# A change to a kernel

A Trainium2 kernel in Tile. Each change is traced through the code before it is run; then its result is given, and at the end why.

## The inputs

From the reference program:

~~~python
D_MODEL = 2048
BATCH = 1
SEQ = 256
DEPTH = 1
CHUNK = 64
EPS = 1e-6
SSM_D_INNER = 2048
SSM_HEAD_DIM = 64
SSM_HEADS = SSM_D_INNER // SSM_HEAD_DIM
SSM_GROUPS = 4
SSM_HEADS_PER_GROUP = SSM_HEADS // SSM_GROUPS
SSM_STATE = 128
SSM_CONV = 4
SSD_CHUNK = 64
SSM_CONV_DIM = SSM_D_INNER + 2 * SSM_GROUPS * SSM_STATE
ATTN_HEADS = 16
ATTN_HEAD_DIM = 128
ATTN_D = ATTN_HEADS * ATTN_HEAD_DIM
IDX_HEADS = 16
IDX_HEAD_DIM = 64
TOPK_MAX = 256
ATTN_SCALE = ATTN_HEAD_DIM ** -0.5
IDX_SCALE = (IDX_HEAD_DIM ** -0.5) * (IDX_HEADS ** -0.5)
N_BRANCHES = 2
IN_SPLITS = (
    SSM_D_INNER,
    SSM_CONV_DIM,
    SSM_HEADS,
    ATTN_D,
    ATTN_D,
    ATTN_D,
    ATTN_D,
    IDX_HEADS * IDX_HEAD_DIM,
    IDX_HEAD_DIM,
    IDX_HEADS,
    N_BRANCHES * D_MODEL,
)
D_IN = sum(IN_SPLITS)
BRANCH_IN = SSM_D_INNER + ATTN_D
kernel_name = "hybrid_ssd_dsa_gated_block"
_drawn_inputs = setup_inputs
def setup_inputs(seed: int = 0) -> dict:
    key = jax.random.key(seed)
    ks = jax.random.split(key, 14)
    f32 = jnp.float32
    x = jax.random.normal(ks[0], (BATCH, SEQ, D_MODEL), f32)
    w_in = jax.random.normal(ks[1], (DEPTH, D_MODEL, D_IN), f32) * D_MODEL ** -0.5
    conv_w = jax.random.normal(ks[2], (DEPTH, SSM_CONV, SSM_CONV_DIM), f32) * SSM_CONV ** -0.5
    conv_b = jax.random.normal(ks[3], (DEPTH, SSM_CONV_DIM), f32) * 0.02
    dt0 = jnp.exp(jax.random.uniform(ks[4], (DEPTH, SSM_HEADS), f32, np.log(1e-3), np.log(1e-1)))
    dt_bias = dt0 + jnp.log(-jnp.expm1(-dt0))
    a_log = jnp.log(jax.random.uniform(ks[5], (DEPTH, SSM_HEADS), f32, 1.0, 16.0))
    d_skip = 1.0 + 0.1 * jax.random.normal(ks[6], (DEPTH, SSM_HEADS), f32)
    gn_m = 1.0 + 0.02 * jax.random.normal(ks[7], (DEPTH, SSM_D_INNER), f32)
    gate_bias = 0.02 * jax.random.normal(ks[8], (DEPTH, N_BRANCHES * D_MODEL), f32)
    w_branch = jax.random.normal(ks[9], (DEPTH, BRANCH_IN, D_MODEL), f32) * (BRANCH_IN // N_BRANCHES) ** -0.5
    w_out = jax.random.normal(ks[10], (DEPTH, D_MODEL, D_MODEL), f32) * D_MODEL ** -0.5
    norm_in = 1.0 + 0.02 * jax.random.normal(ks[11], (DEPTH, D_MODEL), f32)
    norm_final = 1.0 + 0.02 * jax.random.normal(ks[12], (D_MODEL,), f32)
    return {"x": x, "w_in": w_in, "conv_w": conv_w, "conv_b": conv_b, "dt_bias": dt_bias,
            "a_log": a_log, "d_skip": d_skip, "gn_m": gn_m, "gate_bias": gate_bias,
            "w_branch": w_branch, "w_out": w_out, "norm_in": norm_in, "norm_final": norm_final}
def setup_inputs(seed=0):
    import zlib
    import numpy as np
    out = dict(_drawn_inputs(seed))
    spreads = {}
    factors = {'conv_b': 13.696,
     'gn_m': 85.09,
     'gate_bias': 8.0,
     'norm_in': 3.484,
     'norm_final': 24.634,
     'd_skip': 49.142}
    for name, (base, spread) in spreads.items():
        noise = np.random.default_rng([zlib.crc32(name.encode()), seed]).standard_normal(out[name].shape)
        drawn = base * np.exp(spread * noise) if base else spread * noise
        out[name] = __import__('jax').numpy.asarray(drawn.astype(out[name].dtype))
    for name, factor in factors.items():
        out[name] = (out[name] * factor).astype(out[name].dtype)
    return out
~~~

## The kernel

This version passes the check below.

~~~python
import numpy as np
from contextlib import ExitStack
import concourse.bacc as bacc
import concourse.bass as bass
import concourse.tile as tile
from concourse import mybir
from concourse.bass_utils import run_bass_kernel_spmd
from concourse.masks import make_identity
from concourse._compat import with_exitstack
F32 = mybir.dt.float32
F32R = mybir.dt.float32r
AF = mybir.ActivationFunctionType
ALU = mybir.AluOpType
PSUM = bass.MemoryType.PSUM
DRAM = bass.MemoryType.DRAM
P = 128
T = 256
D = 2048
KB = 16
EPS = 1e-6
BIG = 3.0e38
TAKEN = -3.4e38
FMAX = 3.4028234663852886e38
ATT_SCALE = 128.0 ** -0.5
Z0, XS0, B0, C0, DT0 = 0, 2048, 4096, 4608, 5120
Q0, K0, V0, G0, QI0, KI0, WI0, GM0, GA0 = 5152, 7200, 9248, 11296, 13344, 14368, 14432, 14448, 16496
PN, PCW, PCB, PGN, PDT, PAL = 0, 16, 112, 136, 152, 153
NPAR = 154
NWARM = 10
PIECES = ((0, 2), (2, 4), (4, 8), (8, 12), (12, 16))
AHEAD = 2
def unit_list():
    us = []
    for g in range(4):
        us.append(("T", "in", 0, (B0 + 128 * g, C0 + 128 * g)))
        for a in range(2):
            c = XS0 + 512 * g + 256 * a
            us.append(("T", "in", 0, (c, c + 128)))
        us.append(("N", "in", 0, Z0 + 512 * g))
    for j in range(4):
        us.append(("T", "in", 0, (QI0 + 256 * j, QI0 + 256 * j + 128)))
    for j in range(4):
        us.append(("N", "in", 0, GM0 + 512 * j))
        us.append(("N", "br", 0, 512 * j))
    for j in range(4):
        us.append(("N", "in", 0, V0 + 512 * j))
    for j in range(8):
        for c in (K0, Q0, G0):
            us.append(("T", "in", 0, (c + 256 * j, c + 256 * j + 128)))
    for j in range(4):
        us.append(("N", "in", 0, GA0 + 512 * j))
    for j in range(4):
        us.append(("N", "br", D, 512 * j))
    for j in range(4):
        us.append(("N", "out", 0, 512 * j))
    return us
UNITS = unit_list()
NCHUNK = sum(2 if u[0] == "T" else 4 for u in UNITS)
@with_exitstack
def block_kernel(ctx, tc, W, w0, xT, xn, par, gbias, dsk, nf, out):
    nc = tc.nc
    mm = nc.tensor.matmul
    const = ctx.enter_context(tc.tile_pool(name="const", bufs=1))
    acts = ctx.enter_context(tc.tile_pool(name="acts", bufs=1))
    wraw = ctx.enter_context(tc.tile_pool(name="wraw", bufs=3))
    whi = ctx.enter_context(tc.tile_pool(name="whi", bufs=3))
    wlo = ctx.enter_context(tc.tile_pool(name="wlo", bufs=3))
    dram = ctx.enter_context(tc.tile_pool(name="dram", bufs=1, space=DRAM))
    pacc = ctx.enter_context(tc.tile_pool(name="pacc", bufs=4, space=PSUM))
    paux = ctx.enter_context(tc.tile_pool(name="paux", bufs=4, space=PSUM))
    def acc_tile(name):
        return pacc.tile([P, 2, T], F32, tag="acc", name=name)
    def aux_tile(shape, name):
        return paux.tile(shape, F32, tag="aux", name=name)
    state = {"unit": 0, "chunk": 0, "done": 0}
    ready = []
    pending = []
    def after(n, fn):
        pending.append((state["done"] + n, fn))
    def tick():
        state["done"] += 1
        while True:
            due = [p for p in pending if p[0] <= state["done"]]
            if not due:
                return
            for p in due:
                pending.remove(p)
                p[1]()
    def w_tiles():
        return (wraw.tile([P, 2048], F32, tag="raw", name="raw"),
                whi.tile([P, 2048], F32R, tag="hi", name="hi"),
                wlo.tile([P, 2048], F32R, tag="lo", name="lo"))
    def split(hi, lo, raw):
        nc.scalar.activation(hi, raw, AF.Copy)
        nc.vector.tensor_sub(lo, raw, hi.bitcast(F32))
    def fetch(hi=None, lo=None):
        i = state["chunk"]
        if i == NCHUNK:
            return
        state["chunk"] += 1
        if hi is None:
            raw, hi, lo = w_tiles()
        else:
            raw = wraw.tile([P, 2048], F32, tag="raw", name="raw")
        nc.sync.dma_start(raw, W[i])
        split(hi, lo, raw)
        ready.append((hi, lo))
    def next_chunk():
        while len(ready) < 1 + AHEAD and state["chunk"] < NCHUNK - 4:
            fetch()
        return ready.pop(0)
    def chunk_t(acc, hi, lo, half, ks, ah, al, lo_last=False):
        hv = hi.rearrange("p (k b c) -> p k b c", k=8, b=2)
        lv = lo.rearrange("p (k b c) -> p k b c", k=8, b=2)
        def one(wv, a, k, cb, first=False, last=False):
            kk = half * 8 + k
            mm(acc[:, cb, :], wv[:, k, cb], a[:, kk, :], start=first and kk == 0 and cb == 0,
               stop=last and kk == KB - 1, skip_group_check=True)
        for part_ks in ([ks] if lo_last else [[k] for k in ks]):
            for k in part_ks:
                for cb in range(2):
                    one(hv, ah, k, cb, first=True)
                    one(hv, al, k, cb)
            for k in part_ks:
                for cb in range(2):
                    one(lv, ah, k, cb, last=True)
    def gemm_t(ah, al):
        assert UNITS[state["unit"]][0] == "T"
        state["unit"] += 1
        acc = acc_tile("acc_t")
        for half in range(2):
            hi, lo = next_chunk()
            chunk_t(acc, hi, lo, half, range(8), ah, al)
            if half == 0:
                tick()
        return acc
    def chunk_n(acc, hi, lo, q, tb, ah, al, c=slice(0, 512)):
        hv = hi.rearrange("p (k c) -> p k c", k=4)
        lv = lo.rearrange("p (k c) -> p k c", k=4)
        ts = slice(tb * P, tb * P + P)
        for k in range(4):
            kk = q * 4 + k
            mm(acc[:, c], ah[:, kk, ts], hv[:, k, c], start=kk == 0, stop=False)
            mm(acc[:, c], al[:, kk, ts], hv[:, k, c], start=False, stop=False)
            mm(acc[:, c], ah[:, kk, ts], lv[:, k, c], start=False, stop=kk == KB - 1)
    def gemm_n(ah, al):
        assert UNITS[state["unit"]][0] == "N"
        state["unit"] += 1
        acc = [pacc.tile([P, 512], F32, tag="acc", name=f"acc_n{tb}") for tb in range(2)]
        for q in range(4):
            hi, lo = next_chunk()
            for tb in range(2):
                chunk_n(acc[tb], hi, lo, q, tb, ah, al)
            if q < 3:
                tick()
        return acc
    part = const.tile([P, NPAR], F32, name="part")
    nc.sync.dma_start(part, par)
    ones = const.tile([P, P], F32, name="ones")
    nc.gpsimd.memset(ones, 1.0)
    warm = const.tile([P, 1], F32, name="warm")
    nc.scalar.activation(warm, ones[:, 0:1], AF.Copy)
    mhalf = const.tile([P, 2], F32, name="mhalf")
    nc.gpsimd.memset(mhalf, -0.5)
    ident = const.tile([P, P], F32, name="ident")
    make_identity(nc, ident)
    xh = acts.tile([P, KB, T], F32R, name="xh")
    xl = acts.tile([P, KB, T], F32R, name="xl")
    xraw = acts.tile([P, KB, T], F32, tag="ya", name="xraw")
    sq = acts.tile([P, KB, T], F32, tag="yb", name="sq")
    xTv = xT.rearrange("p (k t) -> p k t", t=T)
    pw = aux_tile([P, P], "pw")
    for _ in range(NWARM):
        mm(pw, ones, ones, start=True, stop=True)
    acc_start = [acc_tile(f"acc_start{u}") for u in range(2)]
    prn = aux_tile([P, 2], "prn")
    for k0, k1 in PIECES:
        ks = slice(k0, k1)
        if k0 % 8 == 0:
            wt = [w_tiles() for u in range(2)]
        ws = slice(256 * (k0 % 8), 256 * (k0 % 8) + 256 * (k1 - k0))
        nc.sync.dma_start(xraw[:, ks, :], xTv[:, ks, :])
        for u in range(2):
            nc.sync.dma_start(wt[u][0][:, ws], W[2 * u + k0 // 8][:, ws])
        for k in range(k0, k1):
            g = part[:, PN + k:PN + k + 1]
            nc.scalar.activation(xh[:, k, :], xraw[:, k, :], AF.Copy, scale=g)
            nc.vector.scalar_tensor_tensor(xl[:, k, :], xraw[:, k, :], g, xh[:, k, :].bitcast(F32),
                                           ALU.mult, ALU.subtract)
        for u in range(2):
            raw, hi, lo = wt[u]
            split(hi[:, ws], lo[:, ws], raw[:, ws])
        for u in range(2):
            raw, hi, lo = wt[u]
            chunk_t(acc_start[u], hi, lo, k0 // 8, range(k0 % 8, k0 % 8 + k1 - k0), xh, xl, True)
    state["unit"], state["chunk"] = 2, 4
    for k0, k1 in PIECES:
        ks = slice(k0, k1)
        nc.scalar.activation(sq[:, ks, :], xraw[:, ks, :], AF.Square)
        nc.vector.tensor_reduce(xraw[:, k0, :], sq[:, ks, :].rearrange("p k t -> p t k"),
                                axis=mybir.AxisListType.X, op=ALU.add)
    raw, hi, lo = w_tiles()
    nw = KB * 112
    nc.sync.dma_start(raw[:, :nw], w0)
    split(hi[:, :nw], lo[:, :nw], raw[:, :nw])
    fetch()
    for tb in range(2):
        for i, (k0, k1) in enumerate(PIECES):
            mm(prn[:, tb:tb + 1], xraw[:, k0, tb * P:tb * P + P], ones[:, 0:1],
               start=i == 0, stop=i == len(PIECES) - 1)
    rn = const.tile([P, 2], F32, name="rn")
    nc.vector.tensor_scalar(rn, prn, 1.0 / D, EPS, ALU.mult, ALU.add)
    nc.gpsimd.tensor_tensor(rn, rn, mhalf, op=ALU.pow)
    acc0 = aux_tile([P, T], "acc0")
    hv = hi[:, :nw].rearrange("p (k c) -> p k c", c=112)
    lv = lo[:, :nw].rearrange("p (k c) -> p k c", c=112)
    for k in range(KB):
        mm(acc0[:112], hv[:, k, :], xh[:, k, :], start=k == 0, stop=False)
        mm(acc0[:112], hv[:, k, :], xl[:, k, :], start=False, stop=False)
        mm(acc0[:112], lv[:, k, :], xh[:, k, :], start=False, stop=k == KB - 1)
    rbc = const.tile([P, T], F32, name="rbc")
    rbc2 = rbc[:, None, :].to_broadcast([P, 2, T])
    kidx = const.tile([P, T], F32, name="kidx")
    kdw = const.tile([P, T], F32, name="kdw")
    def along_free():
        dg = const.tile([P, T], F32, name="dg")
        prb = aux_tile([P, T], "prb")
        for tb in range(2):
            ts = slice(tb * P, tb * P + P)
            nc.vector.tensor_scalar(dg[:, ts], ident, rn[:, tb:tb + 1], None, ALU.mult)
            mm(prb[:, ts], ones, dg[:, ts], start=True, stop=True)
        nc.vector.tensor_copy(rbc, prb)
        nc.vector.tensor_mul(kidx[:64], acc0[:64], rbc[:64])
        nc.vector.tensor_mul(kdw[64:112], acc0[64:112], rbc[64:112])
        nc.scalar.dma_start(kidx[64:128], kidx[0:64])
    along_free()
    acc_start.append(gemm_t(xh, xl))
    ssm = ExitStack()
    grp = ssm.enter_context(tc.tile_pool(name="grp", bufs=1))
    grp2 = ssm.enter_context(tc.tile_pool(name="grp2", bufs=2))
    tri = const.tile([P, 384], F32, name="tri")
    nc.gpsimd.memset(tri, 1.0)
    for o in (0, 256):
        nc.gpsimd.affine_select(tri[:, o:o + P], tri[:, o:o + P], pattern=[[1, P]],
                                compare_op=ALU.is_ge, fill=0.0, base=0, channel_multiplier=-1)
    dskb = const.tile([P, 32], F32, name="dskb")
    nc.scalar.dma_start(dskb, dsk.partition_broadcast(P))
    nat = const.tile([P, 352], F32, name="nat")
    adr = dram.tile([32, T], F32, name="adr")
    H = slice(64, 96)
    d1 = grp2.tile([P, 6, T], F32, tag="E", name="d1")
    d2 = grp2.tile([P, 6, T], F32, tag="E", name="d2")
    xd, ab, e, s, s2, pl = (d1[:, i, :] for i in range(6))
    m0, dt, al, R, rmask = (d2[:, i, :] for i in range(5))
    an = d2[:, 5, 0:1]
    Z = grp.tile([P, 6, P], F32, tag="yt", name="Z")
    nc.gpsimd.memset(rmask[H], 1.0)
    nc.gpsimd.memset(rmask[H].rearrange("p (c i) -> p c i", i=64)[:, :, 0:1], 0.0)
    nc.vector.tensor_scalar(xd[H], kdw[H], part[H, PDT:PDT + 1], None, ALU.add)
    nc.vector.scalar_tensor_tensor(ab[H], xd[H], -1.0, xd[H], ALU.mult, ALU.max)
    nc.scalar.activation(e[H], ab[H], AF.Exp, scale=-1.0)
    nc.scalar.activation(an[H], part[H, PAL:PAL + 1], AF.Exp)
    nc.vector.tensor_scalar(s2[H], e[H], 2.0, None, ALU.add)
    nc.vector.reciprocal(s2[H], s2[H])
    nc.vector.tensor_mul(s[H], e[H], s2[H])
    nc.vector.tensor_mul(s2[H], s[H], s[H])
    nc.vector.tensor_scalar(pl[H], s2[H], 1.0 / 15.0, None, ALU.mult)
    for n in (13, 11, 9, 7, 5, 3):
        nc.vector.scalar_tensor_tensor(pl[H], pl[H], 1.0 / n, s2[H], ALU.add, ALU.mult)
    nc.vector.scalar_tensor_tensor(pl[H], pl[H], 1.0, s[H], ALU.add, ALU.mult)
    nc.vector.tensor_scalar(m0[H], xd[H], 0.0, None, ALU.max)
    nc.vector.scalar_tensor_tensor(dt[H], pl[H], 2.0, m0[H], ALU.mult, ALU.add)
    nc.vector.tensor_scalar(ab[H], dt[H], an[H], -1.0, ALU.mult, ALU.mult)
    nc.vector.tensor_tensor_scan(al[H], rmask[H], ab[H], 0.0, ALU.mult, ALU.add)
    nc.scalar.dma_start(adr, al[H])
    alv = al[H].rearrange("p (c i) -> p c i", i=64)
    nc.vector.tensor_sub(R[H].rearrange("p (c i) -> p c i", i=64),
                         alv[:, :, 63:64].to_broadcast([32, 4, 64]), alv)
    A1, A2 = al[H, 127:128], al[H, 191:192]
    for zi, o in ((0, 0), (4, P)):
        nc.vector.tensor_scalar(Z[H, zi, :], al[H, o:o + P], -1.0, None, ALU.mult)
    nc.vector.tensor_copy(Z[H, 1, 0:64], R[H, 0:64])
    nc.vector.tensor_copy(Z[H, 1, 64:P], Z[H, 0, 64:P])
    nc.vector.tensor_scalar(Z[H, 2, 0:64], R[H, 0:64], A1, None, ALU.add)
    nc.vector.tensor_copy(Z[H, 2, 64:P], R[H, 64:P])
    nc.vector.tensor_scalar(Z[H, 3, :], Z[H, 2, :], A2, None, ALU.add)
    nc.vector.tensor_copy(Z[H, 5, 0:64], R[H, P:P + 64])
    nc.vector.tensor_copy(Z[H, 5, 64:P], Z[H, 4, 64:P])
    def natural_dt():
        pn = aux_tile([P, 352], "pn")
        for i in range(6):
            nc.tensor.transpose(pn[:, 32 * i:32 * i + 32], Z[H, i, :], ident[H, H])
        for tb in range(2):
            o = 192 + 32 * tb
            nc.tensor.transpose(pn[:, o:o + 32], dt[H, tb * P:tb * P + P], ident[H, H])
            o = 256 + 48 * tb
            nc.tensor.transpose(pn[:, o:o + 48], kdw[64:112, tb * P:tb * P + P], ident[64:112, 64:112])
        nc.vector.tensor_copy(nat[:, 0:256], pn[:, 0:256])
        nc.vector.tensor_scalar(nat[:, 256:352], pn[:, 256:352], 1.0 / 32.0, None, ALU.mult)
    after(2, natural_dt)
    S0 = nat[:, 0:128].rearrange("p (c h) -> p h c", h=32)
    S1 = nat[:, 128:192].rearrange("p (c h) -> p h c", h=32)
    dtn = nat[:, 192:256].rearrange("p (b h) -> p b h", h=32)
    def widx(tb, h):
        o = 256 + 48 * tb + 32 + h
        return nat[:, o:o + 1]
    yh = acts.tile([P, KB, T], F32R, tag="ya", name="yh")
    yl = acts.tile([P, KB, T], F32R, tag="yb", name="yl")
    def conv_silu(acc, blocks, pool, name):
        u = grp.tile([P, 2, T], F32, tag="u", name="u")
        c = grp2.tile([P, 2, T], F32, tag="c", name="c")
        o = pool.tile([P, 2, T], F32, tag=name, name=name)
        nc.vector.tensor_mul(u, acc, rbc2)
        for b, blk in enumerate(blocks):
            wv = [part[:, PCW + 4 * blk + k:PCW + 4 * blk + k + 1] for k in range(4)]
            nc.scalar.activation(c[:, b, :], u[:, b, :], AF.Identity,
                                 bias=part[:, PCB + blk:PCB + blk + 1], scale=wv[3])
            for sh in (1, 2, 3):
                nc.vector.scalar_tensor_tensor(c[:, b, sh:], u[:, b, :T - sh], wv[3 - sh],
                                               c[:, b, sh:], ALU.mult, ALU.add)
        nc.scalar.activation(o, c, AF.Silu)
        return o
    def decay(g, acb, bc):
        pcb = aux_tile([P, 384], "pcb")
        mm(pcb[:, 0:256], bc[:, 0, 0:P], bc[:, 1, :], start=True, stop=False, skip_group_check=True)
        mm(pcb[:, 256:384], bc[:, 0, P:T], bc[:, 1, P:T], start=False, stop=True, skip_group_check=True)
        cbt = grp2.tile([P, 384], F32, tag="cbt", name="cbt")
        nc.vector.tensor_mul(cbt, pcb, tri)
        M = []
        for a in range(2):
            E = grp2.tile([P, 4, 384], F32, tag="E", name="E")
            hs = slice(8 * g + 4 * a, 8 * g + 4 * a + 4)
            as_ = acb[:, 4 * a:4 * a + 4, :]
            nc.vector.tensor_tensor(E[:, :, 0:256].rearrange("p h (c i) -> p h c i", i=64),
                                    as_.rearrange("p h (c i) -> p h c i", i=64),
                                    S0[:, hs, :, None].to_broadcast([P, 4, 4, 64]), op=ALU.add)
            nc.vector.tensor_tensor(E[:, :, 256:384].rearrange("p h (c i) -> p h c i", i=64),
                                    as_[:, :, P:T].rearrange("p h (c i) -> p h c i", i=64),
                                    S1[:, hs, :, None].to_broadcast([P, 4, 2, 64]), op=ALU.add)
            nc.scalar.activation(E, E, AF.Relu, scale=-1.0)
            nc.scalar.activation(E, E, AF.Exp, scale=-1.0)
            nc.vector.tensor_mul(E, E, cbt[:, None, :].to_broadcast([P, 4, 384]))
            M.append(E)
        return M
    def natural_x(g, a, xs, xdt, xD):
        px = aux_tile([P, 2, 4, 64], "px")
        pxf = px.rearrange("p b h c -> p b (h c)")
        for tb in range(2):
            for cb in range(2):
                nc.tensor.transpose(pxf[:, tb, cb * P:cb * P + P], xs[:, cb, tb * P:tb * P + P], ident)
        hs = slice(8 * g + 4 * a, 8 * g + 4 * a + 4)
        ov = slice(256 * a, 256 * a + 256)
        nc.vector.tensor_mul(xdt[:, :, ov].rearrange("p b (h c) -> p b h c", c=64), px,
                             dtn[:, :, hs][:, :, :, None].to_broadcast([P, 2, 4, 64]))
        nc.vector.tensor_mul(xD[:, :, ov].rearrange("p b (h c) -> p b h c", c=64), px,
                             dskb[:, None, hs, None].to_broadcast([P, 2, 4, 64]))
    def mix(M, xdt, xD, sz):
        ss = grp2.tile([P, 2], F32, tag="ss", name="ss")
        yt = grp.tile([P, 2, 512], F32, tag="yt", name="yt")
        for tb in range(2):
            py = aux_tile([P, 512], "py")
            for h in range(8):
                E = M[h // 4][:, h % 4, :]
                hc = slice(64 * h, 64 * h + 64)
                if tb == 0:
                    mm(py[:, hc], E[:, 0:P], xdt[:, 0, hc], start=h == 0, stop=h == 7,
                       skip_group_check=True)
                else:
                    mm(py[:, hc], E[:, P:T], xdt[:, 0, hc], start=h == 0, stop=False,
                       skip_group_check=True)
                    mm(py[:, hc], E[:, T:384], xdt[:, 1, hc], start=False, stop=h == 7,
                       skip_group_check=True)
            nc.vector.tensor_add(yt[:, tb, :], py, xD[:, tb, :])
            nc.vector.tensor_mul(yt[:, tb, :], yt[:, tb, :], sz[:, tb, :])
            nc.scalar.activation(sz[:, tb, :], yt[:, tb, :], AF.Square, accum_out=ss[:, tb:tb + 1])
        nc.gpsimd.tensor_scalar(ss, ss, 1.0 / 512.0, EPS, ALU.mult, ALU.add)
        nc.gpsimd.tensor_tensor(ss, ss, mhalf[:, 0:2], op=ALU.pow)
        for tb in range(2):
            nc.scalar.activation(yt[:, tb, :], yt[:, tb, :], AF.Copy, scale=ss[:, tb:tb + 1])
        return yt
    def transposed_y(g, yt):
        for a in range(2):
            pt = aux_tile([P, 2, T], "pt")
            for cb in range(2):
                for tb in range(2):
                    nc.tensor.transpose(pt[:, cb, tb * P:tb * P + P],
                                        yt[:, tb, 256 * a + cb * P:256 * a + cb * P + P], ident)
            for cb in range(2):
                k = 4 * g + 2 * a + cb
                gn = part[:, PGN + k:PGN + k + 1]
                nc.scalar.activation(yh[:, k, :], pt[:, cb, :], AF.Copy, scale=gn)
                nc.vector.scalar_tensor_tensor(yl[:, k, :], pt[:, cb, :], gn, yh[:, k, :].bitcast(F32),
                                               ALU.mult, ALU.subtract)
    for g in range(4):
        acb = grp.tile([P, 8, T], F32, tag="acb", name="acb")
        nc.scalar.dma_start(acb, adr[8 * g:8 * g + 8, :].partition_broadcast(P))
        acc = acc_start[0] if g == 0 else gemm_t(xh, xl)
        bc = conv_silu(acc, (16 + g, 20 + g), grp, "bc")
        if g > 0:
            tick()
        M = []
        after(3 if g == 0 else 2, lambda g=g, acb=acb, bc=bc, M=M: M.extend(decay(g, acb, bc)))
        xdt = grp.tile([P, 2, 512], F32, tag="xdt", name="xdt")
        xD = grp.tile([P, 2, 512], F32, tag="xD", name="xD")
        for a in range(2):
            early = g == 0
            acc = acc_start[1 + a] if early else gemm_t(xh, xl)
            xs = conv_silu(acc, (4 * g + 2 * a, 4 * g + 2 * a + 1), grp2, "xs")
            after((3 if g == 0 else 4) + a, lambda g=g, a=a, xs=xs, xdt=xdt, xD=xD: natural_x(g, a, xs, xdt, xD))
            if not early:
                tick()
        accz = gemm_n(xh, xl)
        sz = grp.tile([P, 2, 512], F32, tag="sz", name="sz")
        for tb in range(2):
            nc.scalar.activation(sz[:, tb, :], accz[tb], AF.Silu, scale=rn[:, tb:tb + 1])
        def finish(g=g, M=M, xdt=xdt, xD=xD, sz=sz):
            yt = mix(M, xdt, xD, sz)
            after(3, lambda: transposed_y(g, yt))
        after(4 if g == 0 else 2, finish)
        tick()
    mb = const.tile([P, 384], F32, name="mb")
    zero = grp.tile([P, T], F32, tag="u", name="zero")
    nc.gpsimd.memset(zero, 0.0)
    sc = grp.tile([P, 384], F32, tag="bc", name="sc")
    kbh = grp.tile([P, 2, T], F32R, tag="xdt", name="kbh")
    kbl = grp.tile([P, 2, T], F32R, tag="xD", name="kbl")
    for t in (kbh, kbl):
        nc.vector.tensor_copy(t, zero[:, None, :].to_broadcast([P, 2, T]))
    for i in range(2):
        r = slice(64 * i, 64 * i + 64)
        nc.scalar.activation(kbh[r, i, :], kidx[r], AF.Copy)
        nc.vector.tensor_sub(kbl[r, i, :], kidx[r], kbh[r, i, :].bitcast(F32))
    def index_scores(pair, qh, ql):
        cb = pair % 2
        pi = [aux_tile([P, 2, n], f"pi{n}") for n in (P, T)]
        for tb in range(2):
            ts = slice(tb * P, tb * P + P)
            n = (P, T)[tb]
            mm(pi[tb], qh[:, cb, ts], kbh[:, :, :n], start=True, stop=False)
            mm(pi[tb], ql[:, cb, ts], kbh[:, :, :n], start=False, stop=False)
            mm(pi[tb], qh[:, cb, ts], kbl[:, :, :n], start=False, stop=True)
        for tb, c in ((0, slice(0, P)), (1, slice(P, 384))):
            rl = grp2.tile([P, 2, T], F32, tag="xs", name="rl")
            n = (P, T)[tb]
            nc.scalar.activation(rl[:, :, :n], pi[tb], AF.Relu)
            for i in range(2):
                h = 2 * pair + i
                if h == 0:
                    nc.vector.tensor_scalar(sc[:, c], rl[:, i, :n], widx(tb, h), None, ALU.mult)
                else:
                    nc.vector.scalar_tensor_tensor(sc[:, c], rl[:, i, :n], widx(tb, h), sc[:, c],
                                                   ALU.mult, ALU.add)
    for j in range(4):
        acc = gemm_t(xh, xl)
        qi = grp2.tile([P, 2, T], F32, tag="c", name="qi")
        qh = grp2.tile([P, 2, T], F32R, tag="qh", name="qh")
        ql = grp2.tile([P, 2, T], F32R, tag="ql", name="ql")
        nc.vector.tensor_mul(qi, acc, rbc2)
        nc.scalar.activation(qh, qi, AF.Copy)
        nc.vector.tensor_sub(ql, qi, qh.bitcast(F32))
        for i in range(2):
            after(2 + i, lambda pair=2 * j + i, qh=qh, ql=ql: index_scores(pair, qh, ql))
        tick()
    def select():
        hidden = (slice(64, P), slice(P + 192, 384))
        for c in hidden:
            nc.vector.memset(sc[0:64, c], -BIG)
        wk = grp.tile([P, 384], F32, tag="u", name="wk")
        m8 = const.tile([P, 16], F32, name="m8")
        nc.vector.tensor_copy(wk, sc)
        for r in range(8):
            for i, c in enumerate((slice(0, P), slice(P, 384))):
                b8 = m8[:, 8 * i:8 * i + 8]
                nc.vector.max(b8, wk[:, c])
                nc.vector.match_replace(wk[:, c], in_to_replace=b8, in_values=wk[:, c], imm_value=TAKEN)
        nc.vector.tensor_scalar(mb, wk, TAKEN, None, ALU.is_equal)
        nc.vector.scalar_tensor_tensor(mb, sc, FMAX, mb, ALU.is_le, ALU.mult)
        nc.vector.scalar_tensor_tensor(mb, sc, -FMAX, mb, ALU.is_ge, ALU.mult)
        nc.vector.tensor_scalar(mb, mb, -1.0, BIG, ALU.add, ALU.mult)
        for c in hidden:
            nc.vector.memset(mb[0:64, c], -BIG)
    def gates(acc, c0, out_ap):
        gb = tmp.tile([P, 512], F32, tag="gb", name="gb")
        nc.sync.dma_start(gb, gbias[c0:c0 + 512].partition_broadcast(P))
        for tb in range(2):
            nc.vector.scalar_tensor_tensor(out_ap[:, tb, :], acc[tb], rn[:, tb:tb + 1], gb, ALU.mult, ALU.add)
            nc.scalar.activation(out_ap[:, tb, :], out_ap[:, tb, :], AF.Sigmoid)
    for j in range(4):
        js = slice(512 * j, 512 * j + 512)
        acc = gemm_n(xh, xl)
        tick()
        if j == 0:
            assert not pending
            select()
            ssm.close()
            late = ctx.enter_context(tc.tile_pool(name="late", bufs=1))
            big = ctx.enter_context(tc.tile_pool(name="big", bufs=1))
            merged = late.tile([P, 2, D], F32, name="merged")
            phase = ExitStack()
            tmp = phase.enter_context(tc.tile_pool(name="att", bufs=2))
        sg = tmp.tile([P, 2, 512], F32, tag="sg", name="sgm")
        gates(acc, 512 * j, sg)
        acc = gemm_n(yh, yl)
        for tb in range(2):
            nc.vector.tensor_mul(merged[:, tb, js], acc[tb], sg[:, tb, :])
        tick()
    v = big.tile([P, 2, D], F32, tag="big", name="v")
    for j in range(4):
        acc = gemm_n(xh, xl)
        for tb in range(2):
            nc.scalar.activation(v[:, tb, 512 * j:512 * j + 512], acc[tb], AF.Copy, scale=rn[:, tb:tb + 1])
    cs = (slice(0, P), slice(P, 384))
    def attend(kT, qT, hh, le):
        pl = aux_tile([P, 384], "pl")
        mm(pl[:, 0:P], qT[:, hh, 0:P], kT[:, hh, 0:P], start=True, stop=False, skip_group_check=True)
        mm(pl[:, P:384], qT[:, hh, P:T], kT[:, hh, :], start=False, stop=True, skip_group_check=True)
        st = tmp.tile([P, 4], F32, tag="st", name="st")
        for tb, c in enumerate(cs):
            nc.vector.tensor_tensor_reduce(out=le[:, c], in0=pl[:, c], in1=mb[:, c], scale=-ATT_SCALE,
                                           scalar=FMAX, op0=ALU.add, op1=ALU.min,
                                           accum_out=st[:, tb:tb + 1])
        for tb, c in enumerate(cs):
            nc.scalar.activation(le[:, c], le[:, c], AF.Exp, scale=-1.0, bias=st[:, tb:tb + 1],
                                 accum_out=st[:, 2 + tb:3 + tb])
        nc.vector.reciprocal(st[:, 2:4], st[:, 2:4])
        for tb, c in enumerate(cs):
            nc.vector.tensor_scalar(le[:, c], le[:, c], st[:, 2 + tb:3 + tb], None, ALU.mult)
    def flip(les):
        t = tmp.tile([P, 2, 3, P], F32, tag="pT", name="pT", bufs=1)
        lv = les.rearrange("p h (b c) -> p h b c", b=3)
        for i in range(4):
            for j in range(4):
                si, sj = slice(32 * i, 32 * i + 32), slice(32 * j, 32 * j + 32)
                nc.vector.transpose(t[sj, :, :, si], lv[si, :, :, sj])
        return [t[:, hh].rearrange("p b c -> p (b c)") for hh in range(2)]
    def weigh(j, pT, sg):
        po = aux_tile([P, 2, T], "po")
        for hh in range(2):
            c = slice(256 * j + P * hh, 256 * j + P * hh + P)
            mm(po[:, hh, :], v[:, 0, c], pT[hh][:, 0:T], start=hh == 0, stop=False, skip_group_check=True)
            mm(po[:, hh, P:T], v[:, 1, c], pT[hh][:, T:384], start=False, stop=True, skip_group_check=True)
        nc.vector.tensor_mul(sg, po, sg)
        nc.scalar.activation(yh[:, 2 * j:2 * j + 2, :], sg, AF.Copy)
        nc.vector.tensor_sub(yl[:, 2 * j:2 * j + 2, :], sg, yh[:, 2 * j:2 * j + 2, :].bitcast(F32))
    for j in range(8):
        kq = []
        for name in ("kT", "qT"):
            acc = gemm_t(xh, xl)
            t = tmp.tile([P, 2, T], F32, tag=name, name=name)
            nc.vector.tensor_mul(t, acc, rbc2)
            kq.append(t)
            if name == "kT":
                tick()
        pT = []
        def softmax(kq=kq, pT=pT):
            les = tmp.tile([P, 2, 384], F32, tag="le", name="le")
            for hh in range(2):
                attend(*kq, hh, les[:, hh, :])
            pT.extend(flip(les))
        after(2, softmax)
        tick()
        acc = gemm_t(xh, xl)
        sg = tmp.tile([P, 2, T], F32, tag="sg", name="sga")
        nc.vector.tensor_mul(sg, acc, rbc2)
        nc.scalar.activation(sg, sg, AF.Silu)
        after(3, lambda j=j, pT=pT, sg=sg: weigh(j, pT, sg))
        tick()
    for j in range(4):
        acc = gemm_n(xh, xl)
        tick()
        if j == 0:
            assert not pending
            ga = big.tile([P, 2, D], F32, tag="big", name="ga")
        gates(acc, D + 512 * j, ga[:, :, 512 * j:512 * j + 512])
    phase.close()
    tmp = ctx.enter_context(tc.tile_pool(name="fin", bufs=2))
    mh, ml = xh, xl
    def transposed_m(j):
        t = tmp.tile([P, 4, T], F32, tag="mT", name="mT")
        mv = merged.rearrange("p b (k c) -> p b k c", c=P)[:, :, 4 * j:4 * j + 4, :]
        tv = t.rearrange("p k (b t) -> p b k t", b=2)
        for i in range(4):
            for n in range(4):
                si, sn = slice(32 * i, 32 * i + 32), slice(32 * n, 32 * n + 32)
                nc.vector.transpose(tv[sn, :, :, si], mv[si, :, :, sn])
        ks = slice(4 * j, 4 * j + 4)
        nc.scalar.activation(mh[:, ks, :], t, AF.Copy)
        nc.vector.tensor_sub(ml[:, ks, :], t, mh[:, ks, :].bitcast(F32))
    for j in range(4):
        js = slice(512 * j, 512 * j + 512)
        acc = gemm_n(yh, yl)
        for tb in range(2):
            t = tmp.tile([P, 512], F32, tag="mt", name="mt")
            nc.vector.tensor_mul(t, acc[tb], ga[:, tb, js])
            nc.vector.tensor_add(merged[:, tb, js], merged[:, tb, js], t)
        transposed_m(j)
        tick()
    x1 = big.tile([P, 2, D], F32, tag="big", name="x1")
    nfb = tmp.tile([P, D], F32, name="nfb", bufs=1)
    nc.scalar.dma_start(nfb, nf.partition_broadcast(P))
    sf = late.tile([P, 2, 5], F32, name="sf")
    rf = late.tile([P, 2], F32, name="rf")
    xnv = xn.rearrange("p (b d) -> p b d", b=2)
    outv = out.rearrange("(b p) d -> p b d", p=P)
    def residual(acc, c0, c1, tb, xr, part_sum):
        nc.vector.tensor_add(x1[:, tb, c0:c1], acc, xr)
        nc.scalar.activation(xr, x1[:, tb, c0:c1], AF.Square, accum_out=part_sum)
    for j in range(4):
        js = slice(512 * j, 512 * j + 512)
        xr = tmp.tile([P, 2, 512], F32, tag="xr", name="xr")
        nc.scalar.dma_start(xr, xnv[:, :, 512 * j:512 * j + 512])
        if j < 3:
            if j == 2:
                hh = acts.tile([P, 2, 2048], F32R, tag="ya", name="hh")
                ll = acts.tile([P, 2, 2048], F32R, tag="yb", name="ll")
            acc = gemm_n(mh, ml)
            tick()
            for tb in range(2):
                residual(acc[tb], 512 * j, 512 * j + 512, tb, xr[:, tb, :], sf[:, tb, j:j + 1])
                nc.vector.tensor_mul(x1[:, tb, js], x1[:, tb, js], nfb[:, js])
    state["unit"] += 1
    while state["chunk"] < NCHUNK - 2:
        fetch()
    for i in range(2):
        fetch(hh[:, i, :], ll[:, i, :])
    for tb in range(2):
        r = rf[:, tb:tb + 1]
        nc.vector.tensor_reduce(r, sf[:, tb, 0:3], axis=mybir.AxisListType.X, op=ALU.add)
        nc.vector.tensor_scalar(r, r, 1.0 / D, EPS, ALU.mult, ALU.add)
        for i in range(2):
            acc = pacc.tile([P, 512], F32, tag="acc", name="acc_last")
            c = slice(256 * i, 256 * i + 256)
            for q in range(4):
                chunk_n(acc, *ready[q], q, tb, mh, ml, c)
            ps = sf[:, tb, 3 + i:4 + i]
            residual(acc[:, c], 1536 + 256 * i, 1792 + 256 * i, tb, xr[:, tb, c], ps)
            nc.gpsimd.tensor_scalar(r, ps, 1.0 / D, r, ALU.mult, ALU.add)
        nc.gpsimd.tensor_tensor(r, r, mhalf[:, 0:1], op=ALU.pow)
        for i, js in enumerate(slice(512 * i, 512 * i + 512) for i in range(4)):
            o = x1[:, tb, js]
            if i == 3:
                nc.vector.scalar_tensor_tensor(o, o, r, nfb[:, js], ALU.mult, ALU.mult)
            elif i == 1:
                nc.scalar.activation(o, o, AF.Copy, scale=r)
            else:
                nc.vector.tensor_scalar(o, o, r, None, ALU.mult)
            (nc.sync, nc.scalar)[i % 2].dma_start(outv[:, tb, js], o)
    assert state["unit"] == len(UNITS) and state["chunk"] == NCHUNK
def pack_weights(w_in, w_branch, w_out):
    src = {"in": w_in, "br": w_branch, "out": w_out}
    W = np.empty((NCHUNK, P, 2048), np.float32)
    i = 0
    for kind, s, r0, c in UNITS:
        w = src[s]
        if kind == "T":
            v = W[i:i + 2].reshape(2, P, 8, 2, P)
            for b in range(2):
                v[:, :, :, b, :] = w[r0:r0 + D, c[b]:c[b] + P].reshape(2, 8, P, P).transpose(0, 2, 1, 3)
            i += 2
        else:
            v = W[i:i + 4].reshape(4, P, 4, 512)
            v[...] = w[r0:r0 + D, c:c + 512].reshape(4, 4, P, 512).transpose(0, 2, 1, 3)
            i += 4
    return W
def kernel(x, w_in, conv_w, conv_b, dt_bias, a_log, d_skip, gn_m, gate_bias,
           w_branch, w_out, norm_in, norm_final):
    f = lambda a: np.asarray(a)
    x2, win = f(x)[0], f(w_in)[0]
    def cols(a, n):
        return np.ascontiguousarray(a.reshape(n, P).T)
    par = np.zeros((P, NPAR), np.float32)
    par[:, PN:PN + 16] = cols(f(norm_in)[0], 16)
    par[:, PCW:PCW + 96] = f(conv_w)[0].reshape(4, 24, P).transpose(2, 1, 0).reshape(P, 96)
    par[:, PCB:PCB + 24] = cols(f(conv_b)[0], 24)
    par[:, PGN:PGN + 16] = cols(f(gn_m)[0], 16)
    par[64:96, PDT] = f(dt_bias)[0]
    par[64:96, PAL] = f(a_log)[0]
    w0 = np.concatenate([win[:, KI0:KI0 + 64], win[:, DT0:DT0 + 32], win[:, WI0:WI0 + 16]], axis=1)
    arrays = {
        "W": pack_weights(win, f(w_branch)[0], f(w_out)[0]),
        "w0": np.ascontiguousarray(w0.reshape(KB, P, 112).transpose(1, 0, 2)).reshape(P, KB * 112),
        "xT": np.ascontiguousarray(x2.T.reshape(KB, P, T).transpose(1, 0, 2)).reshape(P, KB * T),
        "xn": np.ascontiguousarray(x2.reshape(2, P, D).transpose(1, 0, 2)).reshape(P, 2 * D),
        "par": par,
        "gbias": np.ascontiguousarray(f(gate_bias)[0]),
        "dsk": np.ascontiguousarray(f(d_skip)[0]),
        "nf": np.ascontiguousarray(f(norm_final)),
    }
    nc = bacc.Bacc("TRN2", target_bir_lowering=False, num_devices=1)
    args = [nc.dram_tensor(n, a.shape, F32, kind="ExternalInput").ap() for n, a in arrays.items()]
    args.append(nc.dram_tensor("out", (T, D), F32, kind="ExternalOutput").ap())
    with tile.TileContext(nc) as tc:
        block_kernel(tc, *args)
    r = run_bass_kernel_spmd(nc, [arrays], core_ids=[0])
    return r.results[0]["out"].reshape(1, T, D)
~~~

## The check

Each version is built for the chip and then run in the instruction-level simulator with its race detector on. The run must end, and the outputs must be finite and agree with the reference within bounds. A version can fail by a data race, a semaphore race, a deadlock, NaN or inf, wrong values, a read of memory that it has not written, or a refusal by the build. The simulator fills memory that was never written with NaN and refuses most reads of bytes that still belong to an earlier tile. Tile gives a tile its slot at its first write; tiles of one tag take their slots in the order in which the code first writes them, while other ready work may be reordered; a deadlock over slots is found when the kernel is built.

## Change 1, to the kernel above

~~~diff
--- before.py
+++ after.py
@@ -24,8 +24,8 @@
 ATT_SCALE = 128.0 ** -0.5
 Z0, XS0, B0, C0, DT0 = 0, 2048, 4096, 4608, 5120
 Q0, K0, V0, G0, QI0, KI0, WI0, GM0, GA0 = 5152, 7200, 9248, 11296, 13344, 14368, 14432, 14448, 16496
-PN, PCW, PCB, PGN, PDT, PAL = 0, 16, 112, 136, 152, 153
-NPAR = 154
+PN, PCW, PCB, PGN = 0, 16, 112, 136
+NPAR = 152
 NWARM = 10
 PIECES = ((0, 2), (2, 4), (4, 8), (8, 12), (12, 16))
 AHEAD = 2
@@ -57,7 +57,7 @@
 UNITS = unit_list()
 NCHUNK = sum(2 if u[0] == "T" else 4 for u in UNITS)
 @with_exitstack
-def block_kernel(ctx, tc, W, w0, xT, xn, par, gbias, dsk, nf, out):
+def block_kernel(ctx, tc, W, w0, xT, xn, par, gbias, heads, nf, out):
     nc = tc.nc
     mm = nc.tensor.matmul
     const = ctx.enter_context(tc.tile_pool(name="const", bufs=1))
@@ -156,6 +156,8 @@
         return acc
     part = const.tile([P, NPAR], F32, name="part")
     nc.sync.dma_start(part, par)
+    hp = const.tile([P, 96], F32, name="hp")
+    nc.scalar.dma_start(hp, heads.partition_broadcast(P))
     ones = const.tile([P, P], F32, name="ones")
     nc.gpsimd.memset(ones, 1.0)
     warm = const.tile([P, 1], F32, name="warm")
@@ -231,7 +233,7 @@
             mm(prb[:, ts], ones, dg[:, ts], start=True, stop=True)
         nc.vector.tensor_copy(rbc, prb)
         nc.vector.tensor_mul(kidx[:64], acc0[:64], rbc[:64])
-        nc.vector.tensor_mul(kdw[64:112], acc0[64:112], rbc[64:112])
+        nc.scalar.activation(kdw[64:112], acc0[64:112], AF.Copy)
         nc.scalar.dma_start(kidx[64:128], kidx[0:64])
     along_free()
     acc_start.append(gemm_t(xh, xl))
@@ -243,67 +245,77 @@
     for o in (0, 256):
         nc.gpsimd.affine_select(tri[:, o:o + P], tri[:, o:o + P], pattern=[[1, P]],
                                 compare_op=ALU.is_ge, fill=0.0, base=0, channel_multiplier=-1)
-    dskb = const.tile([P, 32], F32, name="dskb")
-    nc.scalar.dma_start(dskb, dsk.partition_broadcast(P))
-    nat = const.tile([P, 352], F32, name="nat")
+    upto, past, step = (grp.tile([P, P], F32, tag=n, name=n) for n in ("upto", "past", "step"))
+    lo64, hi64 = slice(0, 64), slice(64, P)
+    nc.gpsimd.tensor_copy(upto, tri[:, 0:P])
+    nc.gpsimd.memset(upto[lo64, hi64], 0.0)
+    nc.gpsimd.memset(past, 1.0)
+    nc.gpsimd.affine_select(past, past, pattern=[[-1, P]], compare_op=ALU.is_ge, fill=0.0, base=-1,
+                            channel_multiplier=1)
+    nc.gpsimd.tensor_scalar(step, upto, -1.0, None, ALU.mult)
+    nc.gpsimd.tensor_copy(step[lo64, lo64], past[lo64, lo64])
+    nat = const.tile([P, 6, 32], F32, name="nat")
+    S0 = nat[:, 0:4, :].rearrange("p c h -> p h c")
+    S1 = nat[:, 4:6, :].rearrange("p c h -> p h c")
+    dtn = const.tile([P, 2, 32], F32, name="dtn")
+    wid = const.tile([P, 2, 16], F32, name="wid")
     adr = dram.tile([32, T], F32, name="adr")
-    H = slice(64, 96)
-    d1 = grp2.tile([P, 6, T], F32, tag="E", name="d1")
-    d2 = grp2.tile([P, 6, T], F32, tag="E", name="d2")
-    xd, ab, e, s, s2, pl = (d1[:, i, :] for i in range(6))
-    m0, dt, al, R, rmask = (d2[:, i, :] for i in range(5))
-    an = d2[:, 5, 0:1]
-    Z = grp.tile([P, 6, P], F32, tag="yt", name="Z")
-    nc.gpsimd.memset(rmask[H], 1.0)
-    nc.gpsimd.memset(rmask[H].rearrange("p (c i) -> p c i", i=64)[:, :, 0:1], 0.0)
-    nc.vector.tensor_scalar(xd[H], kdw[H], part[H, PDT:PDT + 1], None, ALU.add)
-    nc.vector.scalar_tensor_tensor(ab[H], xd[H], -1.0, xd[H], ALU.mult, ALU.max)
-    nc.scalar.activation(e[H], ab[H], AF.Exp, scale=-1.0)
-    nc.scalar.activation(an[H], part[H, PAL:PAL + 1], AF.Exp)
-    nc.vector.tensor_scalar(s2[H], e[H], 2.0, None, ALU.add)
-    nc.vector.reciprocal(s2[H], s2[H])
-    nc.vector.tensor_mul(s[H], e[H], s2[H])
-    nc.vector.tensor_mul(s2[H], s[H], s[H])
-    nc.vector.tensor_scalar(pl[H], s2[H], 1.0 / 15.0, None, ALU.mult)
-    for n in (13, 11, 9, 7, 5, 3):
-        nc.vector.scalar_tensor_tensor(pl[H], pl[H], 1.0 / n, s2[H], ALU.add, ALU.mult)
-    nc.vector.scalar_tensor_tensor(pl[H], pl[H], 1.0, s[H], ALU.add, ALU.mult)
-    nc.vector.tensor_scalar(m0[H], xd[H], 0.0, None, ALU.max)
-    nc.vector.scalar_tensor_tensor(dt[H], pl[H], 2.0, m0[H], ALU.mult, ALU.add)
-    nc.vector.tensor_scalar(ab[H], dt[H], an[H], -1.0, ALU.mult, ALU.mult)
-    nc.vector.tensor_tensor_scan(al[H], rmask[H], ab[H], 0.0, ALU.mult, ALU.add)
-    nc.scalar.dma_start(adr, al[H])
-    alv = al[H].rearrange("p (c i) -> p c i", i=64)
-    nc.vector.tensor_sub(R[H].rearrange("p (c i) -> p c i", i=64),
-                         alv[:, :, 63:64].to_broadcast([32, 4, 64]), alv)
-    A1, A2 = al[H, 127:128], al[H, 191:192]
-    for zi, o in ((0, 0), (4, P)):
-        nc.vector.tensor_scalar(Z[H, zi, :], al[H, o:o + P], -1.0, None, ALU.mult)
-    nc.vector.tensor_copy(Z[H, 1, 0:64], R[H, 0:64])
-    nc.vector.tensor_copy(Z[H, 1, 64:P], Z[H, 0, 64:P])
-    nc.vector.tensor_scalar(Z[H, 2, 0:64], R[H, 0:64], A1, None, ALU.add)
-    nc.vector.tensor_copy(Z[H, 2, 64:P], R[H, 64:P])
-    nc.vector.tensor_scalar(Z[H, 3, :], Z[H, 2, :], A2, None, ALU.add)
-    nc.vector.tensor_copy(Z[H, 5, 0:64], R[H, P:P + 64])
-    nc.vector.tensor_copy(Z[H, 5, 64:P], Z[H, 4, 64:P])
-    def natural_dt():
-        pn = aux_tile([P, 352], "pn")
-        for i in range(6):
-            nc.tensor.transpose(pn[:, 32 * i:32 * i + 32], Z[H, i, :], ident[H, H])
-        for tb in range(2):
-            o = 192 + 32 * tb
-            nc.tensor.transpose(pn[:, o:o + 32], dt[H, tb * P:tb * P + P], ident[H, H])
-            o = 256 + 48 * tb
-            nc.tensor.transpose(pn[:, o:o + 48], kdw[64:112, tb * P:tb * P + P], ident[64:112, 64:112])
-        nc.vector.tensor_copy(nat[:, 0:256], pn[:, 0:256])
-        nc.vector.tensor_scalar(nat[:, 256:352], pn[:, 256:352], 1.0 / 32.0, None, ALU.mult)
-    after(2, natural_dt)
-    S0 = nat[:, 0:128].rearrange("p (c h) -> p h c", h=32)
-    S1 = nat[:, 128:192].rearrange("p (c h) -> p h c", h=32)
-    dtn = nat[:, 192:256].rearrange("p (b h) -> p b h", h=32)
+    d1 = grp2.tile([P, 8, 2, 32], F32, tag="E", name="d1")
+    xd, ab, e, s, s2, pl, m0, da = (d1[:, i] for i in range(8))
+    d2 = grp2.tile([P, T + 32], F32, tag="E", name="d2")
+    al, an = d2[0:32, 0:T], d2[:, T:T + 32]
+    def softplus():
+        pn = aux_tile([P, 2, 48], "pn")
+        for tb in range(2):
+            nc.tensor.transpose(pn[:, tb, :], kdw[64:112, tb * P:tb * P + P], ident[64:112, 64:112])
+        for tb in range(2):
+            r = rn[:, tb:tb + 1]
+            nc.vector.scalar_tensor_tensor(xd[:, tb, :], pn[:, tb, 0:32], r, hp[:, 0:32], ALU.mult, ALU.add)
+            nc.vector.tensor_scalar(wid[:, tb, :], pn[:, tb, 32:48], r, 1.0 / 32.0, ALU.mult, ALU.mult)
+        nc.vector.scalar_tensor_tensor(ab, xd, -1.0, xd, ALU.mult, ALU.max)
+        nc.scalar.activation(e, ab, AF.Exp, scale=-1.0)
+        nc.scalar.activation(an, hp[:, 32:64], AF.Exp)
+        nc.vector.tensor_scalar(s2, e, 2.0, None, ALU.add)
+        nc.vector.reciprocal(s2, s2)
+        nc.vector.tensor_mul(s, e, s2)
+        nc.vector.tensor_mul(s2, s, s)
+        nc.vector.tensor_scalar(pl, s2, 1.0 / 15.0, None, ALU.mult)
+        for n in (13, 11, 9, 7, 5, 3):
+            nc.vector.scalar_tensor_tensor(pl, pl, 1.0 / n, s2, ALU.add, ALU.mult)
+        nc.vector.scalar_tensor_tensor(pl, pl, 1.0, s, ALU.add, ALU.mult)
+        nc.vector.tensor_scalar(m0, xd, 0.0, None, ALU.max)
+        nc.vector.scalar_tensor_tensor(dtn, pl, 2.0, m0, ALU.mult, ALU.add)
+        nc.vector.scalar_tensor_tensor(da, dtn, -1.0, an[:, None, :].to_broadcast([P, 2, 32]),
+                                       ALU.mult, ALU.mult)
+    def load_acb(g, acb=None):
+        if acb is None:
+            acb = grp.tile([P, 8, T], F32, tag="acb", name="acb")
+        nc.scalar.dma_start(acb, adr[8 * g:8 * g + 8, :].partition_broadcast(P))
+        return acb
+    first_acb = grp.tile([P, 8, T], F32, tag="acb", name="acb")
+    def sums():
+        pa = aux_tile([32, 2, P], "pa")
+        for tb in range(2):
+            mm(pa[:, tb, :], da[:, tb, :], upto, start=True, stop=True)
+        nc.vector.tensor_copy(al, pa.rearrange("p b t -> p (b t)"))
+        nc.scalar.dma_start(adr, al)
+        load_acb(0, first_acb)
+        pS = aux_tile([P, 6, 32], "pS")
+        mm(pS[:, 0, :], upto, da[:, 0, :], start=True, stop=True)
+        mm(pS[:, 4, :], upto, da[:, 1, :], start=True, stop=True)
+        mm(pS[:, 1, :], step, da[:, 0, :], start=True, stop=True)
+        mm(pS[:, 5, :], step, da[:, 1, :], start=True, stop=True)
+        mm(pS[:, 2, :], past, da[:, 0, :], start=True, stop=True)
+        mm(pS[:, 3, :], past, da[:, 0, :], start=True, stop=False)
+        mm(pS[:, 3, :], ones[lo64, :], da[lo64, 1, :], start=False, stop=True)
+        for c in (0, 4):
+            nc.vector.tensor_scalar(nat[:, c, :], pS[:, c, :], -1.0, None, ALU.mult)
+        nc.vector.tensor_copy(nat[:, 1:4, :], pS[:, 1:4, :])
+        nc.vector.tensor_copy(nat[:, 5, :], pS[:, 5, :])
+    softplus()
+    after(2, sums)
     def widx(tb, h):
-        o = 256 + 48 * tb + 32 + h
-        return nat[:, o:o + 1]
+        return wid[:, tb, h:h + 1]
     yh = acts.tile([P, KB, T], F32R, tag="ya", name="yh")
     yl = acts.tile([P, KB, T], F32R, tag="yb", name="yl")
     def conv_silu(acc, blocks, pool, name):
@@ -353,7 +365,7 @@
         nc.vector.tensor_mul(xdt[:, :, ov].rearrange("p b (h c) -> p b h c", c=64), px,
                              dtn[:, :, hs][:, :, :, None].to_broadcast([P, 2, 4, 64]))
         nc.vector.tensor_mul(xD[:, :, ov].rearrange("p b (h c) -> p b h c", c=64), px,
-                             dskb[:, None, hs, None].to_broadcast([P, 2, 4, 64]))
+                             hp[:, None, 64 + 8 * g + 4 * a:64 + 8 * g + 4 * a + 4, None].to_broadcast([P, 2, 4, 64]))
     def mix(M, xdt, xD, sz):
         ss = grp2.tile([P, 2], F32, tag="ss", name="ss")
         yt = grp.tile([P, 2, 512], F32, tag="yt", name="yt")
@@ -392,8 +404,7 @@
                 nc.vector.scalar_tensor_tensor(yl[:, k, :], pt[:, cb, :], gn, yh[:, k, :].bitcast(F32),
                                                ALU.mult, ALU.subtract)
     for g in range(4):
-        acb = grp.tile([P, 8, T], F32, tag="acb", name="acb")
-        nc.scalar.dma_start(acb, adr[8 * g:8 * g + 8, :].partition_broadcast(P))
+        acb = first_acb if g == 0 else load_acb(g)
         acc = acc_start[0] if g == 0 else gemm_t(xh, xl)
         bc = conv_silu(acc, (16 + g, 20 + g), grp, "bc")
         if g > 0:
@@ -673,8 +684,6 @@
     par[:, PCW:PCW + 96] = f(conv_w)[0].reshape(4, 24, P).transpose(2, 1, 0).reshape(P, 96)
     par[:, PCB:PCB + 24] = cols(f(conv_b)[0], 24)
     par[:, PGN:PGN + 16] = cols(f(gn_m)[0], 16)
-    par[64:96, PDT] = f(dt_bias)[0]
-    par[64:96, PAL] = f(a_log)[0]
     w0 = np.concatenate([win[:, KI0:KI0 + 64], win[:, DT0:DT0 + 32], win[:, WI0:WI0 + 16]], axis=1)
     arrays = {
         "W": pack_weights(win, f(w_branch)[0], f(w_out)[0]),
@@ -683,7 +692,7 @@
         "xn": np.ascontiguousarray(x2.reshape(2, P, D).transpose(1, 0, 2)).reshape(P, 2 * D),
         "par": par,
         "gbias": np.ascontiguousarray(f(gate_bias)[0]),
-        "dsk": np.ascontiguousarray(f(d_skip)[0]),
+        "heads": np.concatenate([f(dt_bias)[0], f(a_log)[0], f(d_skip)[0]]),
         "nf": np.ascontiguousarray(f(norm_final)),
     }
     nc = bacc.Bacc("TRN2", target_bir_lowering=False, num_devices=1)
~~~

### Trace

1. Hunks in order.
 - `PDT`, `PAL` go and `NPAR` becomes 152.
 - Argument `dsk` becomes `heads`.
 - A const tile `hp` [P,96] is loaded on the scalar queue.
 - `kdw[64:112]` becomes a ScalarE copy of `acc0`, without `rbc`.
 - The `H`-partition dt block, `Z`, `natural_dt` and `dskb` go. In their place come `upto`, `past`, `step` (grp, three new tags), a smaller `nat`, `dtn`, `wid`, re-shaped `d1`/`d2` (tag "E"), `softplus`, `load_acb`, `first_acb`, `sums`, and aux tiles `pn`, `pa`, `pS`.
 - `xD` reads `hp`, and the g loop takes `first_acb`.
 - The host packs `heads`.

2. Host and `hp`. `np.concatenate([f(dt_bias)[0], f(a_log)[0], f(d_skip)[0]])` gives 96 floats, broadcast to [P,96]. The array order is W, w0, xT, xn, par, gbias, heads, nf, which matches the signature. Columns 0:32 are the bias, 32:64 a_log, 64:96 d_skip. For g=3, a=1 the slice is 64+24+4=92 to 96, the last four, and inside the tile. No use of `PDT`, `PAL`, `dskb` or `dsk` remains in the new text.

3. Is the missing scale restored once, and once only? `kdw` now holds raw projections in rows 64:112, all written by the `acc0[:112]` matmuls. `pn[:, tb, :]` is the [128,48] transpose, with time on partitions. `xd = pn*r + hp[:, 0:32]` uses `r = rn[:, tb:tb+1]`, the per-time factor that `rbc` spread along the free axis. `wid = pn[:, tb, 32:48]*r/32` equals the old `nat` columns 256:352. `kidx` keeps its `rbc`. Each product has one scale, so the algebra holds.

4. Operand rules in `softplus`. `scalar_tensor_tensor` has one PSUM input (`pn`) and one SBUF input (`hp`), and the Trainium skill's PSUM page limits VectorE to one PSUM tensor, so this is legal. GpSimd work touches only `upto`, `past`, `step` and `tri`, all SBUF. The ScalarE copy reads PSUM. Two engines read `acc0`'s bank (VectorE for `kidx`, ScalarE for `kdw`); Tile serializes same-bank pairs of two engines, so no collision follows.

5. Masks by hand. `tri[:,0:P]` keeps i−p≥0, so it is 1 for p≤i. `upto[lo64, hi64]` is zeroed, giving p≤i within one 64-chunk. `past` keeps p−i−1≥0, hence p>i. `step` is −`upto`, with the low/low block replaced by `past`.

6. `pa`. The lhsT `da[:, tb, :]` is [128,32] and rhs `upto` [128,128], so the output is [32,128]: at t=0 it is da[0], at t=63 the sum of 0..63, at t=64 da[64] alone, at t=127 the sum of 64..127. That is the old reset scan. `da = dtn*(-1)*an` has the old sign. The second `start=True` clears the bank's bits but not the data, and the tb=0 group is already finished, so its values stay.

7. `nat` against the removed `Z`, row j.
 - Column 0: −al in block 0, from `pS[:,0]` negated. Column 4: the same for block 1.
 - Column 1: j<64 sums p>j below 64, which is R; j≥64 gives −al. Column 5 repeats it with block 1.
 - Column 2: p>j over all 128: j=0 gives R+A1, j=100 gives R.
 - Column 3 adds `ones[lo64, :]` times `da[lo64, 1, :]`, the total of chunk 2, the old A2 = al[191].
 The copies cover 0 and 4 negated, 1:4 and 5 plain: all six columns.

8. Can another `start=True` clear column 3's bits between its two matmuls? The other five `pS` matmuls precede the pair in code order, and the two of the pair are adjacent. `step` is a few GpSimd ops queued before `softplus`, while every `pS` matmul needs `da`, the end of some twenty VectorE ops. Other traffic goes to other aux or acc tiles, and two live tiles never share a bank. No realistic order splits the pair.

9. Timing of closures. After the third starting `gemm_t`, done=1. `softplus()` is emitted at once; `after(2, sums)` is due at 3. In g=0 `decay` is due at 4, `natural_x` at 4 and 5. `gemm_n` ticks to 2, 3, 4, so `sums` is emitted before `decay`. Names captured by `sums` (`da`, `al`, `upto`, `step`, `past`, `nat`, `first_acb`) are not rebound later in the function. `dtn` is written in `softplus`, before `natural_x`.

10. Is `first_acb` read before it is written? Its slot is taken at the DMA in `load_acb(0, first_acb)` within `sums`, and that DMA follows `nc.scalar.dma_start(adr, al)`. The DMA page of the Trainium skill says one queue does not order a later read after an earlier write; only the completion semaphore does. `adr` is a tile of the dram pool, so Tile records the read-after-write and emits that wait. `load_acb(1)` comes in the g=1 iteration, with done=5, after `decay` of g=0, so the single "acb" slot frees in code order.

11. Tag "E", two slots. `d1` is first written at `xd`, `d2` at `an`, then the two `E` tiles of `decay`. `d1` ends with the `pS` matmuls, `d2` with the `adr` DMA; both lie in `sums`, emitted before `decay`. No cycle forms. Only `d2[0:32, 0:T]` and the `an` columns are read, both written. Aux order is pw, prn, acc0, prb, pn, pa, pS with four banks, and all readers of the first four are already emitted when `pn`, `pa` and `pS` come.

12. Space, bytes per partition. Const: 608+384+512+32+32+512+32+1024·4+1536+768+256+128+1536+64 = 10,496. Acts 65,536; weights 73,728; sum 149,760. Grp: 1536+8192+2048+4096+2048+3·4096 = 30,208. Grp2: 2·(6144+4·2048+1536+32) = 31,808. Total 211,776, below about 208 KiB.
 The attention phase is larger: 149,760 + late 16,480 + big 16,384 + att 29,760 = 212,384. Const shrank from 10,528 there (the old part padded to 640, dskb 128, nat 1408), so that peak does not grow. The new grp total stays under a peak that already fits.

13. Numerics. Before, +al_i and −al_j came from the same scan values; now they come from separate fp32 matmuls. With norm_in scaled by 3.484, al can reach about a thousand in size, so the mismatch is about 1e-4 in an exponent. `Relu` still clips positive excess, and masked entries are zeroed by `cbt`. The values stay finite. The check's bounds are not printed, so this leaves a small doubt.

14. Weighing. No operand, slot, ordering or algebra fault was found. The riskiest new access is the deferred read of `acb` through DRAM, closed by `load_acb(0, first_acb)` standing after the `adr` write inside `sums`, with `decay` due one tick later. What doubt remains is the accuracy of step 13 and the shared bank of `pS`. The forecast is a pass.

Verdict before the run: it passes the check (chance of passing: 86 in 100).

### Result

The version passed the check.

## Why change 1 passed

A near version produced NaN or inf:

~~~text
NonfiniteError: adr_616 has 262144 nan elements, 100%
~~~

From that version to this one:

~~~diff
--- before.py
+++ after.py
@@ -288,4 +288,10 @@
         nc.vector.scalar_tensor_tensor(da, dtn, -1.0, an[:, None, :].to_broadcast([P, 2, 32]),
                                        ALU.mult, ALU.mult)
+    def load_acb(g, acb=None):
+        if acb is None:
+            acb = grp.tile([P, 8, T], F32, tag="acb", name="acb")
+        nc.scalar.dma_start(acb, adr[8 * g:8 * g + 8, :].partition_broadcast(P))
+        return acb
+    first_acb = grp.tile([P, 8, T], F32, tag="acb", name="acb")
     def sums():
         pa = aux_tile([32, 2, P], "pa")
@@ -294,4 +300,5 @@
         nc.vector.tensor_copy(al, pa.rearrange("p b t -> p (b t)"))
         nc.scalar.dma_start(adr, al)
+        load_acb(0, first_acb)
         pS = aux_tile([P, 6, 32], "pS")
         mm(pS[:, 0, :], upto, da[:, 0, :], start=True, stop=True)
@@ -398,6 +405,5 @@
                                                ALU.mult, ALU.subtract)
     for g in range(4):
-        acb = grp.tile([P, 8, T], F32, tag="acb", name="acb")
-        nc.scalar.dma_start(acb, adr[8 * g:8 * g + 8, :].partition_broadcast(P))
+        acb = first_acb if g == 0 else load_acb(g)
         acc = acc_start[0] if g == 0 else gemm_t(xh, xl)
         bc = conv_silu(acc, (16 + g, 20 + g), grp, "bc")
~~~

What decides is the order in which the code emits the two uses of `adr`. `done` is 1 after `acc_start.append(gemm_t(xh, xl))`, so `after(2, sums)` is due at 3. The g=0 iteration begins at 1, and `done` reaches 3 only at the second tick inside `gemm_n`.

In the near version the loop's first lines issued `nc.scalar.dma_start(acb, adr[8 * g:8 * g + 8, :].partition_broadcast(P))` before `sums` had emitted `nc.scalar.dma_start(adr, al)`. At that point no write of `adr` existed for Tile to wait on, so the read met unwritten memory, which the simulator fills with NaN. The message's count fits that read: 8 rows × 256 × 128 partitions = 262144, while `adr` itself holds 32 × 256 = 8192. It names `adr_616` but not the instruction; the reads of g=1 to 3 are emitted after the write in both versions, which leaves the g=0 read.

The passing version calls `load_acb(0, first_acb)` right after the write, inside `sums`. Tile then sees write before read and adds the completion wait that the Trainium skill's DMA page requires, since a queue alone does not order them. `decay` is due at 4, after that load, and `load_acb(1)` runs at 5. In the kernel before the change, the `adr` write stood inline ahead of the loop.

On a chip. No chip run of this version is shown, and a pass in the simulator leaves that open.

The trace in hindsight. The forecast was right. Step 10 decided it, with step 9's tick count: the load stands after the `adr` write in `sums`, due at 3, ahead of `decay` at 4.

Step 9 is false in "third starting `gemm_t`": it is the first `gemm_t` call, the other two starting accumulators coming from `chunk_t`; done=1 is right. Step 3 is inexact in "equals the old `nat` columns 256:352": `wid` has 32 columns and equals only 288:304 and 336:352, the ones the old `widx` read; the algebra still holds.

Step 8's "No realistic order" leaned on a guess about scheduling. The byte totals 10,496, 211,776 and 212,384 recount correctly.

The result settles step 13's accuracy doubt within the check's bounds, and shows correct sums from the shared `pS` bank on the simulated schedule; other schedules were not run.

To carry over. When a producer of a DRAM scratch tile is moved into a deferred callback, count the ticks and confirm that every read of that tile, the first loop iteration's included, is emitted after the write, because Tile can only wait on a write already traced.
